# A change to a kernel

A Trainium2 kernel in raw Bass for eight cores. Each change is traced through the code before it is run; then its result is given, and at the end why.

## The inputs

From the reference program:

~~~python
D_MODEL = 1024
BATCH = 8
SEQ = 2048
DEPTH = 1
N_HEADS_A = 4
HEAD_QK = 64
HEAD_V = 2 * HEAD_QK
ATTN_WIDTH = N_HEADS_A * HEAD_V
Q_BLOCK = 128
CONV_WIDTH = 512
CONV_KERNEL = 31
Q_COLS = N_HEADS_A * 2 * HEAD_QK
K_COLS = N_HEADS_A * 2 * HEAD_QK
V_COLS = ATTN_WIDTH
GLU_COLS = 2 * CONV_WIDTH
GATE_COLS = 2 * D_MODEL
IN_COLS = Q_COLS + K_COLS + V_COLS + GLU_COLS + GATE_COLS
D_FF = ((8 * D_MODEL + 3 * 256 - 1) // (3 * 256)) * 256
N_BUCKETS = 32
MAX_EXACT = 16
MAX_DISTANCE = 128
EPS = 1e-6
NEG_INF = -1e30
def setup_inputs(seed: int = 0) -> dict:
    key = jax.random.key(seed)
    ks = jax.random.split(key, 24)
    f = jnp.float32
    nrm = lambda k, shape, s: jax.random.normal(k, shape, f) * s
    L, D = DEPTH, D_MODEL
    return {
        'x': nrm(ks[0], (BATCH, SEQ, D), 1.0),
        'c': nrm(ks[1], (BATCH, D), 1.0),
        'w_ada': nrm(ks[2], (L, D, 6 * D), D ** -0.5),
        'b_ada': nrm(ks[3], (L, 6 * D), 0.02),
        'norm1_g': 1.0 + nrm(ks[4], (L, D), 0.02),
        'norm2_g': 1.0 + nrm(ks[5], (L, D), 0.02),
        'final_g': 1.0 + nrm(ks[6], (D,), 0.02),
        'w_in': nrm(ks[7], (L, D, IN_COLS), D ** -0.5),
        'lambda_q1': nrm(ks[8], (L, HEAD_QK), 0.1),
        'lambda_k1': nrm(ks[9], (L, HEAD_QK), 0.1),
        'lambda_q2': nrm(ks[10], (L, HEAD_QK), 0.1),
        'lambda_k2': nrm(ks[11], (L, HEAD_QK), 0.1),
        'rel_bias': nrm(ks[12], (N_BUCKETS, N_HEADS_A), 0.5),
        'attn_sub_g': 1.0 + nrm(ks[13], (L, HEAD_V), 0.02),
        'w_o_attn': nrm(ks[14], (L, ATTN_WIDTH, D), ATTN_WIDTH ** -0.5),
        'conv_w': nrm(ks[15], (L, CONV_KERNEL, CONV_WIDTH), CONV_KERNEL ** -0.5),
        'conv_b': nrm(ks[16], (L, CONV_WIDTH), 0.02),
        'conv_ln_g': 1.0 + nrm(ks[17], (L, CONV_WIDTH), 0.02),
        'conv_ln_b': nrm(ks[18], (L, CONV_WIDTH), 0.02),
        'w_o_conv': nrm(ks[19], (L, CONV_WIDTH, D), CONV_WIDTH ** -0.5),
        'b_o_conv': nrm(ks[20], (L, D), 0.02),
        'w_out': nrm(ks[21], (L, D, D), D ** -0.5),
        'w_ffn_in': nrm(ks[22], (L, D, 2 * D_FF), D ** -0.5),
        'w_ffn_out': nrm(ks[23], (L, D_FF, D), D_FF ** -0.5),
    }
~~~

## The kernel

This version passes the check below. Parts that the changes do not touch are left out, as marked.

~~~python
import math
from contextlib import ExitStack
import numpy as np
import concourse.bass as bass
import concourse.mybir as mybir
from concourse.bass_utils import run_bass_kernel_spmd
F32 = mybir.dt.float32
BF16 = mybir.dt.bfloat16
U8 = mybir.dt.uint8
AF = mybir.ActivationFunctionType
ALU = mybir.AluOpType
AX = mybir.AxisListType
S = 2048
D = 1024
NT = 16
# ... lines 16 to 19 left out
EPS = 1e-6
ARENA = 207 * 1024
KB = 1024
# ... lines 23 to 25 left out
        self.sem = sem
# ... lines 27 to 30 left out
    def up(self, *point, by=1):
        self.n += by
        self.points[point] = self.n
        return by
    def at(self, *point):
        if self.known is None:
            return 1
        return self.known[self.name][point]
# ... lines 39 to 41 left out
        self.met = {}
    def wait_ge(self, sig, value):
        if self.met.get(sig.name, 0) < value:
            self.e.wait_ge(sig.sem, value)
            self.met[sig.name] = value
class Banks:
    def __init__(self, place):
        self.out = {}
        self.place = place
# ... lines 51 to 53 left out
    def ring(self, *group):
        b = self.first + self.n % self.of
# ... lines 56 to 61 stand in the diff
        return before
def _esize(dt):
    return mybir.dt.size(dt)
K_BADA, K_N1, K_N2, K_BOC, K_G, K_B31, K_CB, K_LG, K_LB = 128, 176, 184, 192, 200, 201, 205, 221, 237
K_MASK, K_BLK, K_ALL = 253, 285, 413
# ... lines 67 to 87 left out
NS = len(STEPS)
CHUNK_END = {g: h * 8 + c for g, (h, c, p) in enumerate(STEPS) if p == c}
def fill_table():
    glu = lambda h: [('G', h, m, w) for m in range(4) for w in (3, 2)]
    qk = lambda h: [('Q', h, w, c) for w in range(2) for c in range(4)]
    conv = lambda h: [('C', h, gl) for gl in range(4)]
    units = (glu(0) + qk(1) + conv(0) + glu(1) + qk(2) + glu(2) + qk(3) + conv(1) + glu(3) + conv(2) + conv(3))
    assert 2 * len(units) == NS
# ... lines 96 to 104 stand in the diff
    def din(name, shape):
# ... lines 106 to 108 left out
    wada_d = din("w_adaT", [48, 128, D])
# ... lines 110 to 121 left out
    win3 = win_d.rearrange("(kc p) n -> p kc n", p=128)
# ... lines 123 to 127 left out
    out4 = out_d.rearrange("(t r m) d -> t m r d", m=4, r=32)
    sigs, place = {}, {}
    with ExitStack() as es:
        mem = es.enter_context(nc.sbuf_tensor("mem", [128, ARENA], U8))
        ps = es.enter_context(nc.psum_tensor("ps", [128, 4096], F32))
        def sig(name):
            sigs[name] = Sig(es.enter_context(nc.semaphore(name)), name, known)
            return sigs[name]
        d_cols, d_c, d_lam, d_fg, d_bias = sig("d_cols"), sig("d_c"), sig("d_lam"), sig("d_fg"), sig("d_bias")
# ... lines 137 to 146 stand in the diff
        d_fw = [sig("d_fw%d" % i) for i in range(2)]
        d_wo = [sig("d_wo%d" % i) for i in range(2)]
        d_out = [sig("d_out%d" % i) for i in range(2)]
        po_set, po_rs, po_step = sig("po_set"), sig("po_rs"), sig("po_step")
        po_xs, po_wb, po_pw, po_cs = sig("po_xs"), sig("po_wb"), sig("po_pw"), sig("po_cs")
        pe_gt, pe_tr, pe_v = sig("pe_gt"), sig("pe_tr"), sig("pe_v")
        pe_q, pe_glu, pe_s, pe_av = sig("pe_q"), sig("pe_glu"), sig("pe_s"), sig("pe_av")
        pe_conv, pe_an, pe_ln = sig("pe_conv"), sig("pe_an"), sig("pe_ln")
# ... lines 155 to 167 stand in the diff
        def at_bank(*group):
            return place[group] if known is None else known["place"][group]
        def V(off, dt, *shape, parts=128):
            n = 1
            for s_ in shape:
                n *= s_
            ap = mem[0:parts, off:off + n * _esize(dt)].bitcast(dt)
            if len(shape) == 2:
                ap = ap.rearrange("p (a b) -> p a b", b=shape[1])
            elif len(shape) == 3:
                ap = ap.rearrange("p (a b c) -> p a b c", b=shape[1], c=shape[2])
            return ap
        def bank(b):
            return ps[:, b * 512:(b + 1) * 512]
# ... lines 182 to 189 left out
        c_cols = V(alloc(K_ALL * 4), F32, K_ALL)
        ident_f = c_cols[:, 0:128]
        bada = c_cols[:, K_BADA:K_BADA + 48]
        n1g, n2g = c_cols[:, K_N1:K_N1 + 8], c_cols[:, K_N2:K_N2 + 8]
# ... lines 194 to 196 left out
        blk = c_cols[:, K_BLK:K_BLK + 128]
        taps = V(alloc(16 * 36 * 4), F32, 16, 36)
# ... lines 199 to 202 left out
        ada = V(alloc(48 * 4), F32, 48)
        A1 = V(alloc(32), F32, 8)
        A2 = V(alloc(32), F32, 8)
# ... lines 206 to 210 left out
        EB = V(alloc(4 * 256 * 2), BF16, 4, 256)
# ... lines 212 to 221 stand in the diff
        tvC, rsC = [V(alloc(64), F32, 16) for _ in range(2)]
        epi = [[V(alloc(32), F32, 2) for _ in range(6)] for _ in range(3)]
# ... lines 224 to 231 left out
        o_UG = alloc(2 * 4160)
        o_WB = alloc(4 * 2304)
        o_WIN = alloc(16 * KB)
        o_TMP = alloc(20 * KB)
# ... lines 236 to 254 left out
        US = [V(o_US + i * 4096, BF16, 4, 512) for i in range(2)]
        USt = [u.rearrange("p m (t n) -> p t m n", t=4) for u in US]
        UG = [V(o_UG + i * 4160, BF16, 4, 520) for i in range(2)]
        WB = [V(o_WB + i * 2304, BF16, 36, 32) for i in range(4)]
        WIN = [V(o_WIN + i * 8192, BF16, 8, 512) for i in range(2)]
        oS = [V(o_TMP + i * 2080, F32, 4, 129) for i in range(3)]
        ant = [V(o_TMP + 6240 + i * 512, BF16, 2, 128) for i in range(3)]
        gluT = [V(o_TMP + 8 * KB + i * 2048, F32, 512) for i in range(2)]
        csq = V(o_TMP + 12 * KB, F32, 512)
        junk_2 = V(o_TMP + 14 * KB, BF16, 1024)
        cs1 = V(o_TMP + 16 * KB, F32, 512)
        cs2 = V(o_TMP + 18 * KB, F32, 512)
        YT = V(o_V, BF16, 8, S)
        assert o_V + 32 * KB <= o_PT
        WG = [V(o_WIN + i * 2048, BF16, 8, 128) for i in range(4)]
        WOA = V(o_WIN + 8 * KB, BF16, 4, D)
# ... lines 271 to 277 stand in the diff
        ln_th = [V(o_TMP + i * KB, F32, 512) for i in (12, 16)]
        ln_zp = THF
# ... lines 280 to 285 stand in the diff
        FW = [V(o_UG, BF16, 8, 512), V(o_WB, BF16, 8, 512)]
# ... lines 287 to 293 left out
        OUTS = [V(o_AN + 12 * KB, F32, 1024), V(o_F + 6144, F32, 1024)]
# ... lines 295 to 297 left out
            return [st * 128, 512 + st * 128, 1536 + st * 128, 2048 + st * 128]
# ... lines 299 to 306 stand in the diff
            q = Waits(e)
            banks = Banks(place)
            def claim(b, s_, *point):
                before = banks.take(b, s_, *point)
                if before is not None:
                    q.wait_ge(before[0], before[0].at(*before[1]))
# ... lines 313 to 340 left out
            def unit_part(unit, half):
# ... lines 342 to 372 left out
                else:
                    gl = unit[2]
                    w = WB[(4 * st + gl) % 4].rearrange("p (q m) c -> p q (m c)", m=4)
                    for s_ in (range(5) if half == 0 else range(5, 9)):
                        I = e.matmul(bank(b), lhsT=w[:, s_, :], rhs=UG[st % 2][:, gl, s_:s_ + 512],
                                     start=(s_ == 0), stop=(s_ == 8))
                    if half:
                        I.then_inc(pe_conv.sem, pe_conv.up(4 * st + gl))
# ... lines 381 to 387 stand in the diff
                I.then_inc(pe_an.sem, pe_an.up(k))
# ... lines 389 to 440 left out
            late_tails = [TAIL[g] for g in range(NS + SK, NSLOT) if g in TAIL]
# ... lines 442 to 448 stand in the diff
                    I = e.matmul(bank(ba), lhsT=WG[f % 4][:, kc, :], rhs=HT[:, kc, m * 512:(m + 1) * 512],
# ... lines 450 to 508 stand in the diff
                                 start=(c == 0), stop=(c == 3))
                I.then_inc(pe_gate.sem, pe_gate.up('c', f, m))
# ... lines 511 to 534 left out
            for hf in range(2):
                q.wait_ge(ac_ht, ac_ht.at(2, hf * 4 + 3))
                q.wait_ge(dv_ht, dv_ht.at(2, hf * 4 + 3))
                for g in range(11):
# ... lines 539 to 541 left out
                    for fi in range(2):
                        f = 2 * g + fi
                        for tcx in range(2):
# ... lines 545 to 548 left out
                            for kc in range(8):
                                I = e.matmul(bank(ba), lhsT=w[:, kc, fi * 128:(fi + 1) * 128], rhs=H2T[:, kc, sl],
                                             start=(kc == 0), stop=(kc == 7))
                            I.then_inc(pe_ff1.sem, pe_ff1.up(hf, f, tcx, 0))
                            for kc in range(8):
# ... lines 554 to 559 stand in the diff
                for nq in range(4):
                    k = hf * 4 + nq
                    q.wait_ge(d_wo[k % 2], d_wo[k % 2].at(k))
                    for t in range(8):
                        b = banks.ring('ff2', hf, nq, t)
                        claim(b, dv_x2, 'w', hf, nq, t)
                        for f in range(NF):
                            I = e.matmul(bank(b)[:, 0:256], lhsT=ACTT[f][:, t * 128:(t + 1) * 128],
# ... lines 568 to 575 left out
        def _(e):
# ... lines 577 to 602 left out
            for h in range(NH):
                e.activation(out=EB[:, h, :], in_=bias_t[:, h, :], func=AF.Exp,
                             bias=negb31[:, h:h + 1], scale=1.0).then_inc(ac_eb.sem, ac_eb.up(h))
            q.wait_ge(dv_set, dv_set.at('lams'))
            e.activation(out=lams[:, 2:4], in_=lams[:, 0:2], func=AF.Exp).then_inc(ac_lam.sem, ac_lam.up())
            for g in range(NSLOT):
                if g - 3 in CHUNK_END:
# ... lines 610 to 617 stand in the diff
                    if unit[0] == 'G' and unit[3] == 3:
                        _, st, m, _w = unit
                        q.wait_ge(pe_glu, pe_glu.at(st, m, 3))
                        if st or m >= 2:
                            q.wait_ge(dv_u, dv_u.at(*((st, m - 2) if m >= 2 else (st - 1, m + 2))))
                        e.activation(out=gluT[m % 2], in_=bank(at_bank(*unit)), func=AF.Tanh,
                                     scale=0.5).then_inc(ac_glu.sem, ac_glu.up(st, m))
                if g < NS:
# ... lines 626 to 630 left out
                    e.activation(out=PT[g % 4][:, :, 0:n], in_=two_banks(g)[:, :, 0:n], func=AF.Exp,
                                 scale=0.125).then_inc(ac_p.sem, ac_p.up(g))
                if g - 4 in CHUNK_END:
                    k = CHUNK_END[g - 4]
# ... lines 635 to 642 stand in the diff
                    q.wait_ge(dv_u2, dv_u2.at(g - 2))
                e.activation(out=ln_th[g % 2], in_=ln_xn[g % 2], func=AF.Tanh, bias=lnhalf[:, 16 + g:17 + g],
                             scale=lnhalf[:, g:g + 1])
                e.activation(out=ln_zp[g % 2], in_=ln_xn[g % 2], func=AF.Identity, bias=lnhalf[:, 16 + g:17 + g],
                             scale=lnhalf[:, g:g + 1]).then_inc(ac_ln.sem, ac_ln.up(g))
            for it in range(32):
                f, m = GA[it]
                q.wait_ge(pe_gate, pe_gate.at('ga', f, m))
                if it >= 3:
# ... lines 652 to 658 stand in the diff
                    e.activation(out=ln_rstd, in_=ln_rstd, func=AF.Exp,
                                 scale=-0.5).then_inc(ac_var.sem, ac_var.up('rstd'))
                if LN_AT.get(it - 1, 16) < 16:
                    ln_act(LN_AT[it - 1])
            for it in range(32):
                f, m = GA[it]
                q.wait_ge(pe_gate, pe_gate.at('gc', f, m))
# ... lines 666 to 671 left out
                             scale=0.5).then_inc(ac_gate.sem, ac_gate.up('gc', f, m))
# ... lines 673 to 733 left out
        def _(e):
            q = Waits(e)
            def step(I):
                I.then_inc(dv_step.sem, dv_step.up())
            q.wait_ge(d_cols, d_cols.at())
            e.tensor_copy(out=ident_b, in_=ident_f).then_inc(dv_set.sem, dv_set.up('ident'))
            e.tensor_scalar(out=negb31, in0=c_cols[:, K_B31:K_B31 + 4], scalar1=-1.0, scalar2=None,
# ... lines 741 to 747 stand in the diff
                                   op1=ALU.mult).then_inc(dv_c.sem, dv_c.up())
# ... lines 749 to 770 left out
            def ada_col(i, src, junk):
                q.wait_ge(dv_ada, dv_ada.n)
                e.scalar_tensor_tensor(out=junk, in0=src, scalar=0.5, in1=cbc, op0=ALU.mult,
                                       op1=ALU.mult, accum_out=ada[:, i:i + 1]).then_inc(dv_ada.sem, dv_ada.up(i))
# ... lines 775 to 820 left out
            def near(g):
# ... lines 822 to 826 left out
                if p == c:
                    e.tensor_tensor(out=pt[:, :, 0:256], in0=pt[:, :, 0:256], in1=ebn, op=ALU.mult)
                    e.tensor_tensor(out=pt[:, :, 256:384], in0=pt[:, :, 256:384], in1=ebn[:, :, 0:128],
                                    op=ALU.mult).then_inc(dv_p.sem, dv_p.up(g))
                else:
                    e.tensor_tensor(out=pt[:, :, 256:384], in0=pt[:, :, 256:384], in1=ebn[:, :, 128:256],
# ... lines 833 to 845 stand in the diff
                                            op1=ALU.mult))
                q.wait_ge(dv_step, dv_step.n)
                for s_ in range(2):
# ... lines 849 to 862 stand in the diff
                e.tensor_copy(out=ANv[:, h, c * 256:(c + 1) * 256], in_=bank_bf(at_bank('an', k))[:, 0:256]).then_inc(
                    dv_an.sem, dv_an.up(k))
# ... lines 865 to 872 left out
            for g in range(NSLOT):
# ... lines 874 to 882 left out
                if 0 <= g - 1 < NS and STEPS[g - 1][2] >= STEPS[g - 1][1] - 1:
                    near(g - 1)
                if g - 3 in CHUNK_END:
# ... lines 886 to 909 stand in the diff
                q.wait_ge(ac_var, ac_var.at('rstd'))
                if g < 16:
# ... lines 912 to 915 left out
                    q.wait_ge(dv_step, dv_step.n)
                    e.tensor_tensor(out=xn, in0=xn, in1=ln_rstd, op=ALU.mult).then_inc(dv_ln.sem, dv_ln.up('xn', g))
                if g >= 2:
# ... lines 919 to 941 stand in the diff
                    I = e.tensor_scalar(out=gdiag[kc], in0=ident_f, scalar1=ada[:, c0 + kc:c0 + kc + 1],
                                        scalar2=None, op0=ALU.mult)
                I.then_inc(dv_gt.sem, dv_gt.up('dg', i))
            def gt_ev(i):
                dst, scl = (gt1bc, 0.5) if i < 3 else (gt2bc, 1.0)
                q.wait_ge(pe_gt, pe_gt.at(i))
                e.tensor_scalar(out=dst[:, (i - 1) % 2 * 512:((i - 1) % 2 + 1) * 512], in0=bank(at_bank('gt', i)),
                                scalar1=scl, scalar2=None, op0=ALU.mult).then_inc(dv_gt.sem, dv_gt.up('bc', i))
            for it in range(32):
                f, m = GA[it]
                q.wait_ge(ac_gate, ac_gate.at('ga', f, m))
                q.wait_ge(pe_gate, pe_gate.at('a', f, m))
# ... lines 954 to 962 stand in the diff
                if it in LN_AT:
                    ln_dve(LN_AT[it])
            for it in range(32):
# ... lines 966 to 968 left out
                step(e.scalar_tensor_tensor(out=tg_ring[it % 2], in0=tg_ring[it % 2], scalar=1.0, in1=cvb_ring[it % 2],
                                            op0=ALU.add, op1=ALU.mult))
# ... lines 971 to 976 stand in the diff
                k = hf * 8 + t
                pr = k // 2
                q.wait_ge(pe_tr, pe_tr.at(2, k))
                q.wait_ge(dv_set, dv_set.at('A2'))
                if hf:
                    q.wait_ge(pe_ff1, pe_ff1.at(0, NF - 1, 1, 1))
                pb = bank_bf(at_bank('tr2', pr, 1)).rearrange("p (a b) -> p a b", b=256)
                c0 = (t - 1) * 128
                for kc in range(4, 8):
# ... lines 986 to 992 stand in the diff
                    sl = slice(n * 512, (n + 1) * 512)
# ... lines 994 to 1010 left out
            for hf in range(2):
                for f in range(NF):
                    for tcx in range(2):
# ... lines 1014 to 1022 left out
                            q.wait_ge(pe_ff2, pe_ff2.at(0, 3, 7))
                        e.scalar_tensor_tensor(out=ACTT[f][:, sl], in0=th, scalar=0.5,
# ... lines 1025 to 1030 stand in the diff
                    for t in range(8):
                        tg_ = hf * 8 + t
# ... lines 1033 to 1052 left out
        def _(e):
# ... lines 1054 to 1093 left out
            def load_stage_w(st):
# ... lines 1095 to 1098 left out
                    q.wait_ge(pe_glu, pe_glu.at(st - 2, 3, 2))
                    q.wait_ge(pe_q, pe_q.at(st - 2, 1, 3))
# ... lines 1101 to 1109 stand in the diff
                norm1(t)
# ... lines 1111 to 1113 left out
            for i in range(2):
                I = e.memset(UG[i][:, :, 0:8], 0.0)
            I.then_inc(po_set.sem, po_set.up('UG'))
            load_stage_w(1)
            def taps_w(g):
# ... lines 1119 to 1121 left out
                else:
                    q.wait_ge(ac_eb, ac_eb.at(3))
                    q.wait_ge(ac_ss, ac_ss.at(1, 15))
                    q.wait_ge(dv_ada, dv_ada.at(15))
                e.tensor_tensor(out=WB[g % 4], in0=taps[:, g, :].unsqueeze(2).broadcast_to([128, 36, 32]),
                                in1=mask.unsqueeze(1).broadcast_to([128, 36, 32]),
# ... lines 1128 to 1136 stand in the diff
                    po_pw.sem, po_pw.up(k))
# ... lines 1138 to 1147 left out
                                op=ALU.mult).then_inc(po_cs.sem, po_cs.up('sq', g))
# ... lines 1149 to 1181 left out
            def load_fw(k):
# ... lines 1183 to 1186 left out
                    q.wait_ge(pe_ff1, pe_ff1.at(k0 // 11, 2 * (k0 % 11) + 1, 1, 1))
# ... lines 1188 to 1195 stand in the diff
                    d_fw[s_].sem, d_fw[s_].up(k, by=16))
# ... lines 1197 to 1236 left out
        def _(e):
# ... lines 1238 to 1252 left out
            e.dma_start(out=bias_t, in_=bias_d.rearrange("p (h q) -> p h q", q=256)).then_inc(
                d_bias.sem, d_bias.up(by=16))
            e.dma_start(out=lamr, in_=bass.AP(lam_d.tensor, 0, [[0, 128], [1, 256]])).then_inc(
                d_lam.sem, d_lam.up(by=16))
# ... lines 1257 to 1303 stand in the diff
_NC_CACHE = {}
# ... lines 1305 to 1308 left out
def kernel(x, c, w_ada, b_ada, norm1_g, norm2_g, final_g, w_in,
# ... lines 1310 to 1316 left out
        _NC_CACHE['nc'] = build_nc()
# ... lines 1318 to 1324 stand in the diff
    cols = np.concatenate([np.eye(128, dtype=np.float32), col(b_ada), col(norm1_g), col(norm2_g), col(b_o_conv),
                           col(attn_sub_g), np.broadcast_to(f(rel_bias)[31:32], (128, 4)), ccol(conv_b),
                           ccol(conv_ln_g), ccol(conv_ln_b), one32, blk], axis=1)
    table = np.concatenate([f(rel_bias), np.full((1, 4), -30000.0, np.float32)])
# ... lines 1329 to 1335 stand in the diff
        "lam4": np.ascontiguousarray(lam4), "bias": np.ascontiguousarray(bias), "w_o_attn": f(w_o_attn)[0],
# ... lines 1337 to 1346 left out
~~~

## The check

Each version is built for the chip and then run in the instruction-level simulator with its race detector on. The run must end, and the outputs must be finite and agree with the reference within bounds. A version can fail by a data race, a semaphore race, a deadlock, NaN or inf, wrong values, a read of memory that it has not written, or a refusal by the build. The simulator fills memory that was never written with NaN and refuses most reads of bytes that still belong to an earlier tile. The race detector takes semaphore waits and drains, with what follows from them, as order. Queue order serves between TensorE's matmuls and transposes, except in the row-tile case below; on another engine it does not order a compute instruction's write after an earlier compute instruction's read, whatever the distance. It also counts as data races, when nothing orders them, two engines on one PSUM bank and 32-partition quadrant, reads included; two matmuls from different row tiles of one tiling mode into one bank and quadrant; and two Pool instructions in which different Q7 cores both read or both write the same 16 partitions, the cores being counted from each operand's start partition. A wait on an engine's compute instruction covers its earlier compute instructions. Most reads of SBUF or PSUM bytes last written under another tensor's name are refused, padding included.

## Change 1, to the kernel above

~~~diff
--- before.py
+++ after.py
@@ -56,6 +56,9 @@
         self.n += 1
         self.place[group] = b
         return b
+    def put(self, b, *group):
+        self.place[group] = b
+        return b
     def take(self, b, sig, *point):
         before = self.out.get(b)
         self.out[b] = (sig, point)
@@ -96,9 +99,11 @@
     at = {g: [(units[g // 2], g % 2)] for g in range(NS)}
     return at, {2 * i + 1: [u] for i, u in enumerate(units)}
 FILL, DONE = fill_table()
-TAIL = {g + 9: k for g, k in CHUNK_END.items()}
-NSLOT = NS + 14
-ADA2 = {36 * (i // 8) + 12 + 3 * (i % 8): 16 + i for i in range(32)}
+TAIL = {g + 11: k for g, k in CHUNK_END.items()}
+NSLOT = NS + 16
+ADA2 = {36 * (i // 2) + 18 + 12 * (i % 2): 16 + i for i in range(8)}
+ADA_C = {2 * i: 24 + i for i in range(16)}
+ADA_F = {2 + 2 * i: 40 + i for i in range(8)}
 WB_AT = {g: i for i, g in enumerate((6, 12, 18, 24, 44, 52, 60, 68, 114, 117, 120, 123, 131, 133, 135, 137))}
 def program(known):
     nc = bass.Bass("TRN2", target_bir_lowering=False)
@@ -137,10 +142,10 @@
         d_taps = sig("d_taps")
         d_x = [sig("d_x%d" % i) for i in range(8)]
         d_wa = [sig("d_wa%d" % i) for i in range(8)]
-        d_wb = [sig("d_wb%d" % i) for i in range(3)]
+        d_wb = [sig("d_wb%d" % i) for i in range(2)]
         d_win = [sig("d_win%d" % i) for i in range(2)]
         d_ug = [sig("d_ug%d" % i) for i in range(2)]
-        d_u2 = [sig("d_u2%d" % i) for i in range(8)]
+        d_u2 = [sig("d_u2%d" % i) for i in range(4)]
         d_wg = [sig("d_wg%d" % i) for i in range(4)]
         d_woa, d_woc, d_wout = sig("d_woa"), sig("d_woc"), sig("d_wout")
         d_x1 = [sig("d_xr%d" % i) for i in range(16)]
@@ -155,13 +160,12 @@
         pe_gate, pe_wout, pe_ff1, pe_ff2 = sig("pe_gate"), sig("pe_wout"), sig("pe_ff1"), sig("pe_ff2")
         ac_c, ac_ss, ac_ht = sig("ac_c"), sig("ac_ss"), sig("ac_ht")
         ac_lam, ac_eb, ac_glu, ac_p, ac_o = sig("ac_lam"), sig("ac_eb"), sig("ac_glu"), sig("ac_p"), sig("ac_o")
-        ac_sq = sig("ac_sq")
+        ac_sq, ac_ant = sig("ac_sq"), sig("ac_ant")
         ac_ln, ac_var, ac_gate, ac_ff = sig("ac_ln"), sig("ac_var"), sig("ac_gate"), sig("ac_ff")
         dv_step = sig("dv_step")
         dv_c, dv_ada, dv_gt, dv_set, dv_v, dv_ht, dv_xs = (sig("dv_c"), sig("dv_ada"), sig("dv_gt"), sig("dv_set"),
                                                           sig("dv_v"), sig("dv_ht"), sig("dv_xs"))
-        dv_q, dv_u, dv_p, dv_d, dv_ant, dv_an = (sig("dv_q"), sig("dv_u"), sig("dv_p"), sig("dv_d"), sig("dv_ant"),
-                                                sig("dv_an"))
+        dv_q, dv_u, dv_p, dv_d, dv_an = sig("dv_q"), sig("dv_u"), sig("dv_p"), sig("dv_d"), sig("dv_an")
         dv_conv, dv_ln, dv_u2, dv_y = sig("dv_conv"), sig("dv_ln"), sig("dv_u2"), sig("dv_y")
         dv_x1, dv_act, dv_x2, dv_out = sig("dv_x1"), sig("dv_act"), sig("dv_x2"), sig("dv_out")
         block = es.enter_context(nc.Block())
@@ -212,10 +216,9 @@
         gcol = V(alloc(32), F32, 1)
         o_rows = alloc(3 * 4096)
         gt1bc, gt2bc, fgbc = [V(o_rows + i * 4096, F32, 1024) for i in range(3)]
-        WADB = [V(o_rows + i * 4096, F32, 1024) for i in range(3)]
+        cbc = fgbc
         o_THF = alloc(4096)
         THF = [V(o_THF + i * 2048, F32, 512) for i in range(2)]
-        cbc = V(o_THF, F32, 1024)
         ssA, tvA, rsA = [V(alloc(64), F32, 16) for _ in range(3)]
         ssB, tvB, rsB = [V(alloc(64), F32, 16) for _ in range(3)]
         ssC = V(alloc(256), F32, 16, 4)
@@ -271,7 +274,8 @@
         WOC = V(o_WB, BF16, 4, D)
         U2 = V(o_PT, BF16, 4, S)
         U2t = V(o_PT, BF16, 4, S).rearrange("p c (m t b r) -> p c t b m r", m=4, t=4, b=4)
-        U2g = [V(o_UG + i * 1024, BF16, 512) for i in range(8)]
+        U2s = [V(o_UG + i * 4096, BF16, 4, 512) for i in range(2)]
+        U2g = [U2s[i // 4][:, i % 4, :] for i in range(8)]
         ln_mean, ln_rstd = V(o_TMP, F32, 512), V(o_TMP + 2 * KB, F32, 512)
         ln_xn = [V(o_TMP + (4 + 2 * i) * KB, F32, 512) for i in range(2)]
         ta_ring = [V(o_TMP + i * KB, F32, 512) for i in (8, 10, 14)]
@@ -280,6 +284,8 @@
         gdiag = [V(o_TMP + 18 * KB + i * 512, F32, 128) for i in range(4)]
         tg_ring = [V(o_TMP + i * 2048, F32, 512) for i in range(2)]
         cvb_ring = [V(o_TMP + 4 * KB + i * 2048, F32, 512) for i in range(2)]
+        wadc = [V(o_TMP + (8 + 4 * i) * KB, F32, 1024) for i in range(2)]
+        junk_c = V(o_TMP + 16 * KB, BF16, 1024)
         WOUT = V(o_AN, BF16, 8, D)
         X1 = [V(o_ACC + i * 4096, F32, 1024) for i in range(8)] + [V(o_HT + i * 4096, F32, 1024) for i in range(8)]
         H2T = V(o_PT, BF16, 8, 1024)
@@ -299,8 +305,13 @@
         def two_banks(g):
             b = g % 2 * 2
             return ps[:, b * 512:(b + 2) * 512].rearrange("p (j c) -> p j c", c=512)
-        LN_AT = {8 + i * 4 // 3: i for i in range(18)}
-        GT_AT = {7: 0, 9: 1, 11: 2, 13: 3, 15: 4}
+        def wadb(i):
+            if i < 24:
+                return (gt1bc, gt2bc)[i % 2]
+            return wadc[i % 2] if i < 40 else gt2bc
+        LN_AT = {6 + i * 4 // 3: i for i in range(18)}
+        GT_AT = {9: 1, 11: 2}
+        GT_F = {19: 3, 20: 4}
         GA = [(f, m) for f in range(8) for m in range(4)]
         @block.tensor
         def _(e):
@@ -381,7 +392,7 @@
             def attn_tail(k):
                 b = banks.ring('an', k)
                 claim(b, dv_an, k)
-                q.wait_ge(dv_ant, dv_ant.at(k))
+                q.wait_ge(ac_ant, ac_ant.at(k))
                 pb = bank_bf(b).rearrange("p (a b) -> p a b", b=128)
                 for s_ in range(2):
                     I = e.transpose(out=pb[:, s_, :], in_=ant[k % 3][:, s_, :], identity=ident_b)
@@ -442,7 +453,7 @@
             banks.first, banks.of = 0, 8
             def gate_a(it):
                 f, m = GA[it]
-                ba = banks.ring('ga', f, m)
+                ba = banks.put(it % 4, 'ga', f, m)
                 claim(ba, ac_gate, 'ga', f, m)
                 q.wait_ge(d_wg[f % 4], d_wg[f % 4].at(f))
                 for kc in range(8):
@@ -450,59 +461,57 @@
                                  start=(kc == 0), stop=(kc == 7))
                 I.then_inc(pe_gate.sem, pe_gate.up('ga', f, m))
             def gt_item(i):
-                if i == 0:
-                    return
-                b = banks.ring('gt', i)
+                b = banks.put(7, 'gt', i) if i < 3 else banks.ring('gt', i)
                 claim(b, dv_gt, 'bc', i)
                 q.wait_ge(dv_gt, dv_gt.at('dg', i))
                 q.wait_ge(po_set, po_set.at('ones'))
                 for kc in range(4):
                     I = e.matmul(bank(b)[:, kc * 128:(kc + 1) * 128], lhsT=ones_f, rhs=gdiag[kc], start=True, stop=True)
                 I.then_inc(pe_gt.sem, pe_gt.up(i))
-            for it in range(4):
+            for it in range(3):
                 gate_a(it)
             for k in late_tails:
                 attn_tail(k)
             q.wait_ge(dv_set, dv_set.at('WOA'))
             for it in range(32):
                 f, m = GA[it]
-                if it + 4 < 32:
-                    gate_a(it + 4)
-                bo = banks.ring('a', f, m)
+                if it + 3 < 32:
+                    gate_a(it + 3)
+                bo = banks.put(4 + it % 3, 'a', f, m)
                 claim(bo, dv_y, 'a', f, m)
                 q.wait_ge(dv_an, dv_an.at(NH * 8 - 1))
                 for c in range(4):
                     I = e.matmul(bank(bo), lhsT=WOA[:, c, f * 128:(f + 1) * 128], rhs=ANv[:, c, m * 512:(m + 1) * 512],
                                  start=(c == 0), stop=(c == 3))
                 I.then_inc(pe_gate.sem, pe_gate.up('a', f, m))
-                if it == 5:
-                    bs, bq = banks.ring('sum'), banks.ring('sq')
-                    claim(bs, dv_ln, 'var')
-                    claim(bq, dv_ln, 'var')
+                if it in (3, 4):
+                    what = 'sum' if it == 3 else 'sq'
+                    b = banks.put(7, what)
+                    claim(b, dv_ln, what)
                     q.wait_ge(po_cs, po_cs.at(15))
-                    e.matmul(bank(bs), lhsT=blk, rhs=cs1, start=True, stop=True)
-                    e.matmul(bank(bq), lhsT=blk, rhs=cs2, start=True, stop=True).then_inc(pe_ln.sem, pe_ln.up())
+                    e.matmul(bank(b), lhsT=blk, rhs=cs1 if it == 3 else cs2, start=True,
+                             stop=True).then_inc(pe_ln.sem, pe_ln.up(what))
                 if it in GT_AT:
                     gt_item(GT_AT[it])
             def gate_c(it):
                 f, m = GA[it]
-                bc_ = banks.ring('gc', f, m)
+                bc_ = banks.put(it % 4, 'gc', f, m)
                 claim(bc_, ac_gate, 'gc', f, m)
                 q.wait_ge(d_wg[f % 4], d_wg[f % 4].at(8 + f))
                 for kc in range(8):
                     I = e.matmul(bank(bc_), lhsT=WG[f % 4][:, kc, :], rhs=HT[:, kc, m * 512:(m + 1) * 512],
                                  start=(kc == 0), stop=(kc == 7))
                 I.then_inc(pe_gate.sem, pe_gate.up('gc', f, m))
-            for it in range(4):
+            for it in range(3):
                 gate_c(it)
             q.wait_ge(d_woc, d_woc.at())
-            for s_ in range(8):
-                q.wait_ge(d_u2[s_], d_u2[s_].at(8 + s_))
+            for st in range(4):
+                q.wait_ge(d_u2[st], d_u2[st].at())
             for it in range(32):
                 f, m = GA[it]
-                if it + 4 < 32:
-                    gate_c(it + 4)
-                bv = banks.ring('c', f, m)
+                if it + 3 < 32:
+                    gate_c(it + 3)
+                bv = banks.put(4 + it % 4, 'c', f, m)
                 claim(bv, ac_gate, 'cv', f, m)
                 for c in range(4):
                     I = e.matmul(bank(bv), lhsT=WOC[:, c, f * 128:(f + 1) * 128], rhs=U2t[:, c, m],
@@ -554,6 +563,8 @@
                                 I = e.matmul(bank(bu), lhsT=w[:, kc, 256 + fi * 128:256 + (fi + 1) * 128],
                                              rhs=H2T[:, kc, sl], start=(kc == 0), stop=(kc == 7))
                             I.then_inc(pe_ff1.sem, pe_ff1.up(hf, f, tcx, 1))
+                        if hf == 0 and f in GT_F:
+                            gt_item(GT_F[f])
                 nbg = list(range(10)) if hf == 0 else []
                 q.wait_ge(dv_act, dv_act.at(hf, NF - 1, 1, 1))
                 unit = 0
@@ -610,8 +621,8 @@
                     k = CHUNK_END[g - 3]
                     q.wait_ge(pe_av, pe_av.at(g - 3))
                     if k >= 3:
-                        q.wait_ge(dv_ant, dv_ant.at(k - 3))
-                        q.wait_ge(ac_sq, ac_sq.at(k - 3))
+                        q.wait_ge(ac_ant, ac_ant.at(k - 3))
+                        q.wait_ge(po_pw, po_pw.at(k - 3))
                     e.copy(out=oS[k % 3], in_=ps[:, 2048:3072].rearrange("p (s c) -> p s c", c=256)[:, :, 0:129]).then_inc(
                         ac_o.sem, ac_o.up(k))
                 for unit in DONE.get(g - 1, ()):
@@ -635,8 +646,17 @@
                     q.wait_ge(dv_d, dv_d.at(k))
                     for s_ in range(2):
                         I = e.activation(out=oS[k % 3][:, 2 + s_, 0:128], in_=oS[k % 3][:, s_, 0:128], func=AF.Square,
-                                         accum_out=epi[k % 3][3][:, s_:s_ + 1])
+                                         scale=1.0 / math.sqrt(128 * EPS), accum_out=epi[k % 3][3][:, s_:s_ + 1])
                     I.then_inc(ac_sq.sem, ac_sq.up(k))
+                if g - 7 in CHUNK_END:
+                    k = CHUNK_END[g - 7]
+                    q.wait_ge(po_pw, po_pw.at(k))
+                    if k >= 3:
+                        q.wait_ge(pe_an, pe_an.at(k - 3))
+                    for s_ in range(2):
+                        I = e.activation(out=ant[k % 3][:, s_, :], in_=oS[k % 3][:, s_, 0:128], func=AF.Identity,
+                                         scale=epi[k % 3][5][:, s_:s_ + 1])
+                    I.then_inc(ac_ant.sem, ac_ant.up(k))
             def ln_act(g):
                 q.wait_ge(dv_ln, dv_ln.at('xn', g))
                 if g >= 2:
@@ -652,7 +672,7 @@
                     q.wait_ge(dv_y, dv_y.at('a', *GA[it - 3]))
                 e.activation(out=ta_ring[it % 3], in_=bank(at_bank('ga', f, m)), func=AF.Tanh,
                              scale=0.5).then_inc(ac_gate.sem, ac_gate.up('ga', f, m))
-                if it == 7:
+                if it == 5:
                     q.wait_ge(dv_ln, dv_ln.at('var'))
                     e.activation(out=ln_rstd, in_=ln_rstd, func=AF.Ln).then_inc(ac_var.sem, ac_var.up('ln'))
                     q.wait_ge(ac_var, ac_var.at('ln'))
@@ -741,7 +761,7 @@
                             op0=ALU.mult).then_inc(dv_set.sem, dv_set.up('b31'))
             e.tensor_scalar(out=lnhalf, in0=c_cols[:, K_LG:K_LG + 32], scalar1=0.5, scalar2=None,
                             op0=ALU.mult).then_inc(dv_set.sem, dv_set.up('ln'))
-            e.tensor_scalar(out=gcol, in0=c_cols[:, K_G:K_G + 1], scalar1=0.8 * math.sqrt(128.0), scalar2=None,
+            e.tensor_scalar(out=gcol, in0=c_cols[:, K_G:K_G + 1], scalar1=0.8 / math.sqrt(EPS), scalar2=None,
                             op0=ALU.mult).then_inc(dv_set.sem, dv_set.up('gcol'))
             q.wait_ge(ac_c, ac_c.at())
             e.scalar_tensor_tensor(out=cbc, in0=th_c, scalar=1.0, in1=cbc, op0=ALU.add,
@@ -833,13 +853,9 @@
                                     op=ALU.mult).then_inc(dv_p.sem, dv_p.up(g))
             def combine(k):
                 o1, o2 = oS[k % 3][:, 0:2, :], oS[k % 3][:, 2:4, :]
-                r2, rho, ep = epi[k % 3][0:3]
+                r2, rho = epi[k % 3][0:2]
                 q.wait_ge(ac_o, ac_o.at(k))
                 q.wait_ge(dv_set, dv_set.at('lam'))
-                if k >= 3:
-                    q.wait_ge(po_pw, po_pw.at(k - 3))
-                e.scalar_tensor_tensor(out=ep, in0=o1[:, :, 128], scalar=128 * EPS, in1=o1[:, :, 128], op0=ALU.mult,
-                                       op1=ALU.mult)
                 step(e.reciprocal(out=r2, in_=o2[:, :, 128]))
                 q.wait_ge(dv_step, dv_step.n)
                 step(e.scalar_tensor_tensor(out=rho, in0=o1[:, :, 128], scalar=neglam[:, 0:1], in1=r2, op0=ALU.mult,
@@ -849,14 +865,6 @@
                     I = e.scalar_tensor_tensor(out=o1[:, s_, 0:128], in0=o2[:, s_, 0:128], scalar=rho[:, s_:s_ + 1],
                                                in1=o1[:, s_, 0:128], op0=ALU.mult, op1=ALU.add)
                 I.then_inc(dv_d.sem, dv_d.up(k))
-            def attn_norm(k):
-                q.wait_ge(po_pw, po_pw.at(k))
-                if k >= 3:
-                    q.wait_ge(pe_an, pe_an.at(k - 3))
-                for s_ in range(2):
-                    I = e.tensor_scalar(out=ant[k % 3][:, s_, :], in0=oS[k % 3][:, s_, 0:128],
-                                        scalar1=epi[k % 3][5][:, s_:s_ + 1], scalar2=None, op0=ALU.mult)
-                I.then_inc(dv_ant.sem, dv_ant.up(k))
             def an_ev(k):
                 q.wait_ge(pe_an, pe_an.at(k))
                 h, c = k // 8, k % 8
@@ -886,24 +894,25 @@
                     combine(CHUNK_END[g - 3])
                 if g in ADA2:
                     i = ADA2[g]
-                    q.wait_ge(d_wb[i % 3], d_wb[i % 3].at(i))
-                    ada_col(i, WADB[i % 3], junk_2)
-                if g - 7 in CHUNK_END:
-                    attn_norm(CHUNK_END[g - 7])
+                    q.wait_ge(d_wb[i % 2], d_wb[i % 2].at(i))
+                    ada_col(i, wadb(i), junk_2)
                 if g == NS:
                     q.wait_ge(d_woa, d_woa.at())
                     e.tensor_scalar(out=WOA, in0=WOA, scalar1=gcol[:, 0:1], scalar2=None,
                                     op0=ALU.mult).then_inc(dv_set.sem, dv_set.up('WOA'))
-            def ln_stats():
-                q.wait_ge(pe_ln, pe_ln.at())
-                bs, bq = at_bank('sum'), at_bank('sq')
-                step(e.tensor_scalar(out=ln_mean, in0=bank(bs), scalar1=1.0 / 512, scalar2=None, op0=ALU.mult))
-                q.wait_ge(dv_step, dv_step.n)
-                step(e.tensor_tensor(out=ln_rstd, in0=ln_mean, in1=ln_mean, op=ALU.mult))
-                q.wait_ge(dv_step, dv_step.n)
-                step(e.scalar_tensor_tensor(out=ln_rstd, in0=bank(bq), scalar=1.0 / 512, in1=ln_rstd, op0=ALU.mult,
-                                            op1=ALU.subtract))
-                q.wait_ge(dv_step, dv_step.n)
+            def ln_mu():
+                q.wait_ge(pe_ln, pe_ln.at('sum'))
+                e.tensor_scalar(out=ln_mean, in0=bank(at_bank('sum')), scalar1=1.0 / 512, scalar2=None,
+                                op0=ALU.mult).then_inc(dv_ln.sem, dv_ln.up('sum'))
+                q.wait_ge(dv_ln, dv_ln.at('sum'))
+                e.tensor_tensor(out=ln_rstd, in0=ln_mean, in1=ln_mean, op=ALU.mult).then_inc(
+                    dv_ln.sem, dv_ln.up('mu2'))
+            def ln_var():
+                q.wait_ge(pe_ln, pe_ln.at('sq'))
+                q.wait_ge(dv_ln, dv_ln.at('mu2'))
+                e.scalar_tensor_tensor(out=ln_rstd, in0=bank(at_bank('sq')), scalar=1.0 / 512, in1=ln_rstd,
+                                       op0=ALU.mult, op1=ALU.subtract).then_inc(dv_ln.sem, dv_ln.up('sq'))
+                q.wait_ge(dv_ln, dv_ln.at('sq'))
                 e.tensor_scalar(out=ln_rstd, in0=ln_rstd, scalar1=EPS, scalar2=None,
                                 op0=ALU.add).then_inc(dv_ln.sem, dv_ln.up('var'))
             def ln_dve(g):
@@ -919,23 +928,23 @@
                     k = g - 2
                     q.wait_ge(ac_ln, ac_ln.at(k))
                     if k >= 8:
-                        q.wait_ge(d_u2[k % 8], d_u2[k % 8].at(k - 8))
+                        q.wait_ge(d_u2[k // 4 - 2], d_u2[k // 4 - 2].at())
                     else:
                         q.wait_ge(pe_conv, pe_conv.at(15))
                     e.scalar_tensor_tensor(out=U2g[k % 8], in0=ln_th[k % 2], scalar=1.0, in1=ln_zp[k % 2], op0=ALU.add,
                                            op1=ALU.mult).then_inc(dv_u2.sem, dv_u2.up(k))
+            def ada_bias(c0, c1):
+                q.wait_ge(dv_ada, dv_ada.at(c1 - 1))
+                e.tensor_tensor(out=ada[:, c0:c1], in0=ada[:, c0:c1], in1=bada[:, c0:c1],
+                                op=ALU.add).then_inc(dv_ada.sem, dv_ada.up('b', c0))
+                q.wait_ge(dv_ada, dv_ada.at('b', c0))
             def gt_item(i):
-                if i == 0:
-                    q.wait_ge(dv_ada, dv_ada.at(47))
-                    e.tensor_tensor(out=ada[:, 16:48], in0=ada[:, 16:48], in1=bada[:, 16:48],
-                                    op=ALU.add).then_inc(dv_ada.sem, dv_ada.up('b'))
-                    q.wait_ge(dv_ada, dv_ada.at('b'))
-                    e.scalar_tensor_tensor(out=A2, in0=ada[:, 32:40], scalar=1.0, in1=n2g, op0=ALU.add,
-                                           op1=ALU.mult).then_inc(dv_set.sem, dv_set.up('A2'))
-                    return
                 c0 = (0, 16, 20, 40, 44)[i]
-                q.wait_ge(dv_ada, dv_ada.at('b'))
-                q.wait_ge(pe_ln, pe_ln.at())
+                if i == 1:
+                    q.wait_ge(pe_ln, pe_ln.at('sq'))
+                    ada_bias(16, 24)
+                elif i == 3:
+                    ada_bias(40, 48)
                 if i >= 2:
                     q.wait_ge(pe_gt, pe_gt.at(i - 1))
                 for kc in range(4):
@@ -954,9 +963,11 @@
                 e.scalar_tensor_tensor(out=YT[:, f, m * 512:(m + 1) * 512], in0=ta_ring[it % 3], scalar=1.0,
                                        in1=bank(at_bank('a', f, m)), op0=ALU.add,
                                        op1=ALU.mult).then_inc(dv_y.sem, dv_y.up('a', f, m))
-                if it == 6:
-                    ln_stats()
-                if it - 1 in GT_AT and GT_AT[it - 1] >= 1:
+                if it == 3:
+                    ln_mu()
+                if it == 4:
+                    ln_var()
+                if it - 1 in GT_AT:
                     gt_ev(GT_AT[it - 1])
                 if it + 1 in GT_AT:
                     gt_item(GT_AT[it + 1])
@@ -971,6 +982,13 @@
                 q.wait_ge(dv_step, dv_step.n)
                 e.tensor_tensor(out=YT[:, f, sl], in0=YT[:, f, sl], in1=tg_ring[it % 2],
                                 op=ALU.add).then_inc(dv_y.sem, dv_y.up('c', f, m))
+                if it in ADA_C:
+                    i = ADA_C[it]
+                    q.wait_ge(d_wb[i % 2], d_wb[i % 2].at(i))
+                    ada_col(i, wadb(i), junk_c)
+            ada_bias(24, 40)
+            e.scalar_tensor_tensor(out=A2, in0=ada[:, 32:40], scalar=1.0, in1=n2g, op0=ALU.add,
+                                   op1=ALU.mult).then_inc(dv_set.sem, dv_set.up('A2'))
             def norm2_ev(hf, t):
                 if t % 2 == 0:
                     return
@@ -986,7 +1004,6 @@
                     I = e.tensor_scalar(out=H2T[:, kc, c0:c0 + 256], in0=pb[:, kc - 4, :],
                                         scalar1=A2[:, kc:kc + 1], scalar2=S2t[:, kc:kc + 1], op0=ALU.mult, op1=ALU.add)
                 I.then_inc(dv_ht.sem, dv_ht.up(2, pr))
-            q.wait_ge(dv_gt, dv_gt.at('bc', 4))
             for t in range(NT):
                 q.wait_ge(d_x1[t], d_x1[t].at())
                 for n in range(2):
@@ -1025,6 +1042,14 @@
                                                in1=bank(at_bank('fu', hf, f, tcx)), op0=ALU.mult,
                                                op1=ALU.mult).then_inc(dv_act.sem, dv_act.up(hf, f, tcx, 1))
                         k += 1
+                    if hf == 0 and f in ADA_F:
+                        i = ADA_F[f]
+                        q.wait_ge(d_wb[i % 2], d_wb[i % 2].at(i))
+                        ada_col(i, wadb(i), junk_c)
+                    if hf == 0 and f - 1 in GT_F:
+                        gt_ev(GT_F[f - 1])
+                    if hf == 0 and f + 1 in GT_F:
+                        gt_item(GT_F[f + 1])
                 nbg = list(range(10)) if hf == 0 else []
                 unit = 0
                 for nq in range(4):
@@ -1101,9 +1126,10 @@
                 for i, c0 in enumerate(win_parts(st)):
                     e.dma_start(out=WIN[s_][:, :, i * 128:(i + 1) * 128], in_=win3[:, :, c0:c0 + 128]).then_inc(
                         d_win[s_].sem, d_win[s_].up(st, by=16))
-            e.dma_start(out=WIN[1], in_=win3[:, :, 1024:1536]).then_inc(d_win[1].sem, d_win[1].up('v', by=16))
             for t in range(4):
                 norm1(t)
+            q.wait_ge(dv_ada, dv_ada.at(11))
+            e.dma_start(out=WIN[1], in_=win3[:, :, 1024:1536]).then_inc(d_win[1].sem, d_win[1].up('v', by=16))
             q.wait_ge(dv_c, dv_c.at())
             e.memset(VA[:, :, :, 128:130], 1.0).then_inc(po_set.sem, po_set.up('VA'))
             for t in range(4, NT):
@@ -1128,9 +1154,13 @@
                                 op=ALU.mult).then_inc(po_wb.sem, po_wb.up(g))
             def attn_power(k):
                 ep, ss, mm, pw = epi[k % 3][2:6]
+                l1 = oS[k % 3][:, 0:2, 128]
+                q.wait_ge(ac_o, ac_o.at(k))
+                if k >= 3:
+                    q.wait_ge(ac_ant, ac_ant.at(k - 3))
+                e.tensor_tensor(out=ep, in0=l1, in1=l1, op=ALU.mult).then_inc(po_step.sem, po_step.up())
+                q.wait_ge(po_step, po_step.n)
                 q.wait_ge(ac_sq, ac_sq.at(k))
-                if k >= 3:
-                    q.wait_ge(dv_ant, dv_ant.at(k - 3))
                 e.tensor_tensor(out=mm, in0=ss, in1=ep, op=ALU.add).then_inc(po_step.sem, po_step.up())
                 q.wait_ge(po_step, po_step.n)
                 e.tensor_tensor(out=pw, in0=mm, in1=neghalf.broadcast_to([128, 2]), op=ALU.pow).then_inc(
@@ -1188,8 +1218,8 @@
                 elif k == 1:
                     q.wait_ge(pe_gate, pe_gate.at('c', 7, 3))
                 else:
-                    for i in range(8):
-                        q.wait_ge(d_u2[i], d_u2[i].at(8 + i))
+                    for st in range(4):
+                        q.wait_ge(d_u2[st], d_u2[st].at())
                 e.dma_start(out=FW[s_][:, :, 0:256], in_=wfi3[:, :, g * 256:(g + 1) * 256]).then_inc(
                     d_fw[s_].sem, d_fw[s_].up('h', k, by=16))
                 e.dma_start(out=FW[s_][:, :, 256:512], in_=wfi3[:, :, DFF + g * 256:DFF + (g + 1) * 256]).then_inc(
@@ -1257,47 +1287,59 @@
             e.dma_start(out=taps, in_=wsc_d.rearrange("p (g s) -> p g s", s=36)).then_inc(
                 d_taps.sem, d_taps.up(by=16))
             def load_wb(i):
-                if i >= 19:
-                    q.wait_ge(dv_ada, dv_ada.at(i - 3))
-                e.dma_start(out=WADB[i % 3], in_=wada_d[i]).then_inc(d_wb[i % 3].sem, d_wb[i % 3].up(i, by=16))
-            for i in range(16, 19):
-                load_wb(i)
+                if i in (18, 19, 20, 21, 22, 23, 26, 27) or 28 <= i < 40:
+                    q.wait_ge(dv_ada, dv_ada.at(i - 2))
+                elif i in (24, 25):
+                    q.wait_ge(dv_u2, dv_u2.at(15))
+                    q.wait_ge(dv_y, dv_y.at('a', 7, 3))
+                elif i == 40:
+                    q.wait_ge(dv_ada, dv_ada.at(38))
+                elif i > 40:
+                    q.wait_ge(dv_ada, dv_ada.at(i - 1))
+                e.dma_start(out=wadb(i), in_=wada_d[i]).then_inc(d_wb[i % 2].sem, d_wb[i % 2].up(i, by=16))
+            load_wb(16)
+            load_wb(17)
             for g in range(NSLOT):
-                if g - 1 in ADA2 and ADA2[g - 1] + 3 < 48:
-                    load_wb(ADA2[g - 1] + 3)
+                if g - 1 in ADA2 and ADA2[g - 1] + 2 < 24:
+                    load_wb(ADA2[g - 1] + 2)
                 for unit in DONE.get(g - 1, ()):
                     if unit[0] == 'G' and unit[2:] == (3, 2):
                         st = unit[1]
                         q.wait_ge(dv_u, dv_u.at(st, 3))
                         if st >= 2:
                             q.wait_ge(pe_conv, pe_conv.at(4 * (st - 2) + 3))
-                        for gl in range(4):
-                            for m in range(4):
-                                e.dma_start(out=UG[st % 2][m * 32:(m + 1) * 32, gl, 8:520],
-                                            in_=US[st % 2][gl * 32:(gl + 1) * 32, m, :]).then_inc(
-                                    d_ug[st % 2].sem, d_ug[st % 2].up(st, by=16))
-            for k in range(16):
-                q.wait_ge(dv_u2, dv_u2.at(k))
+                        for m in range(4):
+                            e.dma_start(out=UG[st % 2][m * 32:(m + 1) * 32, :, 8:520], in_=US[st % 2][:, m, :]).then_inc(
+                                d_ug[st % 2].sem, d_ug[st % 2].up(st, by=16))
+            for st in range(4):
+                q.wait_ge(dv_u2, dv_u2.at(4 * st + 3))
                 for m in range(4):
-                    e.dma_start(out=U2[k % 4 * 32:(k % 4 + 1) * 32, k // 4, m * 512:(m + 1) * 512],
-                                in_=U2g[k % 8][m * 32:(m + 1) * 32, :]).then_inc(
-                        d_u2[k % 8].sem, d_u2[k % 8].up(k, by=16))
+                    e.dma_start(out=U2[:, st, m * 512:(m + 1) * 512], in_=U2s[st % 2][m * 32:(m + 1) * 32, :, :]).then_inc(
+                        d_u2[st].sem, d_u2[st].up(by=16))
             def load_x1(t):
                 e.dma_start(out=X1[t], in_=x_d[t * 128:(t + 1) * 128, :]).then_inc(
                     d_x1[t].sem, d_x1[t].up(by=16))
+            for t in range(4):
+                load_x1(t)
+            load_wb(24)
+            load_wb(25)
+            for t in range(4, 8):
+                load_x1(t)
+                load_wb(2 * t + 18)
+                load_wb(2 * t + 19)
+            for i in range(34, 40):
+                load_wb(i)
+            q.wait_ge(pe_gate, pe_gate.at('gc', 7, 3))
+            for t in range(8, NT):
+                load_x1(t)
+            for i in range(40, 48):
+                load_wb(i)
             q.wait_ge(dv_ada, dv_ada.at(47))
             e.dma_start(out=fgbc, in_=bass.AP(fg_d.tensor, 0, [[0, 128], [1, D]])).then_inc(
                 d_fg.sem, d_fg.up(by=16))
-            for t in range(8):
-                load_x1(t)
-            q.wait_ge(pe_gate, pe_gate.at('gc', 7, 3))
-            for t in range(8, NT):
-                load_x1(t)
             for t in range(NT):
                 q.wait_ge(dv_out, dv_out.at(t))
-                for m in range(4):
-                    e.dma_start(out=out4[t, m], in_=OUTS[t % 2][m * 32:(m + 1) * 32, :]).then_inc(
-                        d_out[t % 2].sem, d_out[t % 2].up(t, by=16))
+                e.dma_start(out=out4[t], in_=OUTS[t % 2]).then_inc(d_out[t % 2].sem, d_out[t % 2].up(t, by=16))
             q.wait_ge(d_out[0], d_out[0].at(14))
             q.wait_ge(d_out[1], d_out[1].at(15))
     return nc, {**{name: s_.points for name, s_ in sigs.items()}, "place": place}
@@ -1318,7 +1360,7 @@
     nc = _NC_CACHE['nc']
     lam4 = np.concatenate([f(lambda_q1)[0], f(lambda_k1)[0], f(lambda_q2)[0], f(lambda_k2)[0]])[None, :]
     col = lambda a: f(a).reshape(-1, 128).T
-    ccol = lambda a: np.tile(f(a).reshape(16, 32).T, (4, 1))
+    ccol = lambda a: np.tile(f(a).reshape(4, 32, 4).transpose(1, 0, 2).reshape(32, 16), (4, 1))
     one32 = np.zeros((128, 32), np.float32)
     one32[np.arange(128), np.arange(128) % 32] = 0.5
     blk = (np.arange(128)[:, None] // 32 == np.arange(128)[None, :] // 32).astype(np.float32)
@@ -1329,7 +1371,7 @@
     bias = table[_bias_index()].transpose(0, 2, 1).reshape(128, 4 * 256)
     w_adaT = f(w_ada)[0].T.reshape(48, 128, D)
     cw = np.concatenate([f(conv_w)[0], np.zeros((1, 512), np.float32)])[_tap_index()]
-    taps = cw.reshape(4, 9, 4, 16, 32).transpose(0, 4, 3, 1, 2).reshape(128, 16 * 36)
+    taps = cw.reshape(4, 9, 4, 4, 32, 4).transpose(0, 4, 3, 5, 1, 2).reshape(128, 16 * 36)
     shared = {
         "w_adaT": np.ascontiguousarray(w_adaT), "cols": np.ascontiguousarray(cols),
         "taps": np.ascontiguousarray(taps), "final_g": f(final_g).reshape(1, D), "w_in": f(w_in)[0],
~~~

### Trace

1. The hunks in order.
 - `Banks.put` fixes a bank. TAIL moves from +9 to +11 and NSLOT from +14 to +16. ADA2 shrinks to columns 16..23; ADA_C takes 24..39 and ADA_F takes 40..47.
 - `d_wb` goes to 2 semaphores and `d_u2` to 4. `dv_ant` becomes `ac_ant`.
 - `cbc` becomes fgbc. `wadb(i)` selects gt1bc, gt2bc or `wadc` (TMP 8–16 KB). `junk_c` is TMP 16–18 KB. U2g becomes views of two U2s blocks.
 - PE: ga in banks 0–3, a in 4–6, sum/sq/gt1/gt2 in 7; gc in 0–3, c in 4–7; gt 3 and 4 move into ff1.
 - ACT takes over attn_norm and its Square gains a scale. DVE loses `ep`, attn_norm and the `bc, 4` wait; ln_stats is split. Pool computes `ep`.
 - Sync: merged UG, U2 and out DMAs, and a new load order. Pool's v load waits for `dv_ada.at(11)`.
 - Host: ccol and taps are reordered.

2. Arithmetic of the norm. ss becomes Σd²/(128·EPS) and ep becomes l1², so pw = (Σd²/(128·EPS) + l1²)^-0.5. The wanted factor is (Σd²/128 + EPS·l1²)^-0.5, which is pw/√EPS. gcol is `0.8 / math.sqrt(EPS)`. The values agree.

3. Does Pool race on oS or epi? It reads column 128 after `ac_o.at(k)`, while combine writes columns 0:128, so the bytes are disjoint. The write of ep waits for `ac_ant.at(k - 3)`, which follows po_pw(k-3) and so the earlier read of ep. pw is rewritten after the same wait. Both Pool operands start at partition 0, and po_step orders ep before mm.

4. ACT's copy into oS for k drops the wait for ac_sq(k-3). Is its write after its own Square still ordered? It waits for `po_pw.at(k - 3)`, and attn_power waited for ac_sq(k-3) before that. Pool's l1 read is covered too, and `ac_ant.at(k - 3)` covers ACT's own read. ss and rho follow from dv_d and ac_o.

5. Could the slots deadlock? Chunk ends are 0, 2, 5, 9, 14, 20, 27, 35, 36, 38, 41. For k=10 the copy is at slot 44 and needs ac_ant(7), issued at slot 42; its ant is at 48 and needs pe_an(7), whose tail is at 46. For k=3 the copy is at 12 and ant(0) at 7. The last end is 143: ant at 150 and tail at 154, below NSLOT 160. Each producer is earlier.

6. Gate-a banks. ga(it) reuses bank it%4 after ACT's ga(it-4). At it=3 PE issues sum on bank 7 after a(3); DVE runs ln_mu at it=3. At it=4 the claim for sq waits for dv_ln 'sum', and ln_var follows on DVE. ACT's wait for 'var' at it=5 needs only ga(4) and a(4), issued before. LN_AT starts at 6, after rstd. gt(1) at it=9 claims bank 7 behind 'sq', and gt(2) at 11 waits for bc 1, done at DVE it=10. The two late tails ring onto banks 6 and 7, so their claims wait for no `ga`. No cycle forms.

7. Gate-c banks: gate_c(it+3) waits for gc(it-1), and ACT reaches it after cv(it-2), which PE has already issued. Bank 7's first c waits for its last claimant, bc 2.

8. Staging buffers. Columns 16..23 alternate gt1bc and gt2bc, each load waiting for `dv_ada.at(i - 2)`. gt_ev(1) overwrites gt1bc after ada_bias waited for dv_ada(23). Loads 24 and 25 wait for dv_u2(15) and dv_y('a',7,3), so ln_th and ta_ring have been read. junk_c covers ln_th[1]; DVE writes it after d_wb(24), itself behind dv_u2(15). gt2bc takes 40..47 singly: 41 onward waits for `dv_ada.at(i - 1)`. gt_ev(3) overwrites it after ada_bias(40, 48) waited for 47. fgbc is loaded over cbc after dv_ada(47).

9. Sync's order: loads 26..33 interleave with X1[4..7], then 34..39. Each needs a column consumed in gate c, which needs no X1. Load 40 waits for dv_ada(38), at it=28. Columns 40..47 are consumed at f=2..16 of hf 0, before any output. The queue progresses.

10. DVE loses its wait for `dv_gt.at('bc', 4)`. Is the read of gt1bc in the x1 loop ordered? The Trainium skill's VectorE page warns that the drain alone does not make a same-engine read-after-write safe. `ada_bias(24, 40)` waits for its own 'b' point, later on DVE than gt_ev(2), which covers gt1bc.

11. gt2bc in ff2: with NF=22, gt_item(3) is at DVE f=18, PE gt(3) at f=19, gt_ev(3) at 20, and gt_ev(4) at 21 after dv_act. PE's ff2 wait for dv_act(21) covers gt_ev(3) but not gt_ev(4). Columns 0–511 serve nq 0 and 1. For nq 2 the ring of 8 has already claimed gt 4's bank, which waits for bc 4, before the matmuls on which DVE waits. Ordered. gdiag's rewrite waits for pe_gt(i-1).

12. The conv permutation. `UG[...][m*32:(m+1)*32, :, 8:520]` is [32,4,512] from [128,512], so in flat order source partition 4r+gl feeds (r, gl). taps and ccol split 512 into (4, 32, 4), the same map. The U2 DMA returns (r, b) to partition 4r+b, matching WOC's rows. For out4, m*32+r is kept. Both sides hold equal element counts (65,536; 131,072 for out). Whether the builder demands equal shapes is not printed, nor does the Trainium skill say. Dim 0 is the partition on every SBUF side.

13. U2s reuse: k=8..11 waits for d_u2[0] and 12..15 for d_u2[1], each 4×16=64 at its last point. The blocks end at o_UG+8192, within 8320. FW[0] waits for all four.

14. Places the printed lines leave open: the FFN buffers near TMP 16–20 KB, and the early issue order around `q.wait_ge(dv_ada, dv_ada.at(11))`. Columns 0..11 precede HT's scale, and Pool has already done norm1(0..3); no printed line makes those columns wait on norm1(4).

15. No fault follows from the printed lines. The riskiest new access is DVE's read of gt2bc in ff2 after the removed wait; the claim on gt 4's bank, before nq 2, orders it. Second is the reshaping DMA, whose flat order agrees with the host's permutation. The forecast is a pass, with remaining risk in unprinted buffer layout and shape checks.

Verdict before the run: it passes the check (chance of passing: 73 in 100).

### Result

The version passed the check. It also gave the right result on a Trainium2 chip.

## Why change 1 passed

A near version failed with a semaphore race:

~~~text
SemaphoreRace: SP (I-12481) increments semaphore 122:d_wb0 from 192 to 208 and is not ordered after DVE (I-10370)'s wait for it >= 192, which can be met by SP (I-12469) (incremented it to 192) and also by this update: on hardware the wait may pass after either.
~~~

From that version to this one:

~~~diff
--- before.py
+++ after.py
@@ -1294,5 +1294,5 @@
                     q.wait_ge(dv_y, dv_y.at('a', 7, 3))
                 elif i == 40:
-                    q.wait_ge(dv_ada, dv_ada.at(23))
+                    q.wait_ge(dv_ada, dv_ada.at(38))
                 elif i > 40:
                     q.wait_ge(dv_ada, dv_ada.at(i - 1))
~~~

The easiest place to break is the reuse of `d_wb[i % 2]` at column 40. Semaphore `d_wb0` counts the even columns from 16 by 16 each, so column 38 brings it to 192 and column 40 to 208. The message's counts then place its instructions: SP (I-12469), which reached 192, is load 38; SP (I-12481), which reached 208, is load 40; and DVE (I-10370), which waits for 192, is the wait before `ada_col(38, ...)`.

In the near version load 40 named `dv_ada.at(23)`. That protects the buffer, since column 23 was the last one staged in `gt2bc`. It does not protect the semaphore. SP had already waited for column 37 at load 39, so `Waits` emitted nothing for 23. The `pe_gate` wait before it does not cover DVE's column 38. Load 40 could therefore add its 16 while DVE still waited for 192.

With `dv_ada.at(38)`, the awaited increment comes from the instruction behind that DVE wait, so 208 follows it. The other loads that reuse a semaphore are covered too: by `i - 2` for 18 to 23 and 26 to 39, by `i - 1` above 40, and for 24 and 25 by the waits on `dv_u2` and `dv_y`, whose points DVE reaches after column 23. The rule is that an increment which a wait did not count, but which could also satisfy it, must be ordered after that wait or after the increments that the wait counted; the message reports the missing order after the wait. The Trainium skill's DMA page gives the hardware reason: early completions of a second DMA in flight can fill the first one's count.

The trace in hindsight. The forecast was right. Step 9 quoted the deciding line, "Load 40 waits for dv_ada(38), at it=28", but only for progress; no step counted `d_wb0`, so the real risk was left unargued.

Step 6 is false in "needs only ga(4) and a(4)": 'var' also needs the sum and sq matmuls through `pe_ln`, both issued by PE by it=4. Step 8 is false in "each load waiting for `dv_ada.at(i - 2)`": of columns 16..23, `load_wb(16)` and `load_wb(17)` have no such wait, and six do.

The result settles step 12's doubt about reshaping DMAs. Steps 11, 7 and 14 lean on left-out lines: DVE's read of gt2bc in ff2, ACT's order in gate c and the FFN buffers.

To carry over. When a staging stream moves to another buffer but keeps its rotating DMA semaphores, check for each load both that the buffer's last reader is done and that the previous wait on the same semaphore has been passed, or that the increments it counted have landed.
